# A change to a kernel

A Trainium2 kernel in raw Bass. Each change is traced through the code before it is run; then its result is given, and at the end why.

## The inputs

From the reference program:

~~~python
D_MODEL = 1024
BATCH = 1
SEQ = 256
DEPTH = 2
N_MIXERS = 2
MIX_WIDTH = D_MODEL
MEM_TOKENS = 256
MEM_HEADS = 4
MEM_WIDTH = MIX_WIDTH // 4
MEM_HEAD_DIM = MEM_WIDTH // MEM_HEADS
MAIN_WIDTH = MIX_WIDTH - MEM_WIDTH
ML_HEADS = 4
ML_HEAD_DIM = MAIN_WIDTH // ML_HEADS
ML_CHUNK = 64
CONV_WIDTH = 4
MLA_HEADS = 6
MLA_NOPE = 128
MLA_ROPE = 64
MLA_QK = MLA_NOPE + MLA_ROPE
MLA_V = MAIN_WIDTH // MLA_HEADS
Q_LORA = 384
KV_LORA = 128
ROPE_THETA = 10000.0
Q_BLOCK = 128
D_FF = 3584
N_EXPERTS = 8
TOP_K = 2
EPS = 1e-6
ML_IN = 4 * MAIN_WIDTH + 2 * ML_HEADS + MEM_WIDTH
MLA_IN = Q_LORA + KV_LORA + MLA_ROPE + MEM_WIDTH
kernel_name = "hybrid_mlstm_mla_memory_moe"
_drawn_inputs = setup_inputs
def setup_inputs(seed: int = 0) -> dict:
    key = jax.random.key(seed)
    ks = iter(jax.random.split(key, 48))
    f32 = jnp.float32
    nrm = lambda shape, fan_in: jax.random.normal(next(ks), shape, f32) * fan_in ** -0.5
    gain = lambda n: 1.0 + 0.02 * jax.random.normal(next(ks), (n,), f32)
    x = jax.random.normal(next(ks), (BATCH, SEQ, D_MODEL), f32)
    mem = jax.random.normal(next(ks), (BATCH, MEM_TOKENS, D_MODEL), f32)
    offset = jax.random.randint(next(ks), (BATCH, 1), 0, 1024, dtype=jnp.int32)
    positions = offset + jnp.arange(SEQ, dtype=jnp.int32)[None, :]
    return {
        "x": x, "mem": mem, "positions": positions,
        "mem_norm": gain(D_MODEL), "w_mem_kv": nrm((D_MODEL, 2 * MEM_WIDTH), D_MODEL),
        "ln_mix0": gain(D_MODEL), "w_in0": nrm((D_MODEL, ML_IN), D_MODEL),
        "conv_w0": nrm((CONV_WIDTH, 2 * MAIN_WIDTH), CONV_WIDTH),
        "b_i0": 0.1 * jax.random.normal(next(ks), (ML_HEADS,), f32),
        "b_f0": 3.0 + 0.1 * jax.random.normal(next(ks), (ML_HEADS,), f32),
        "h_norm0": gain(ML_HEAD_DIM), "mq_norm0": gain(MEM_HEAD_DIM), "mk_norm0": gain(MEM_HEAD_DIM),
        "w_out0": nrm((MIX_WIDTH, D_MODEL), MIX_WIDTH),
        "ln_ffn0": gain(D_MODEL), "w_gate0": nrm((D_MODEL, D_FF), D_MODEL),
        "w_up0": nrm((D_MODEL, D_FF), D_MODEL), "w_down0": nrm((D_FF, D_MODEL), D_FF),
        "ln_mix1": gain(D_MODEL), "w_in1": nrm((D_MODEL, MLA_IN), D_MODEL),
        "cq_norm1": gain(Q_LORA), "ckv_norm1": gain(KV_LORA),
        "w_uq1": nrm((Q_LORA, MLA_HEADS * MLA_QK), Q_LORA),
        "w_ukv1": nrm((KV_LORA, MLA_HEADS * (MLA_NOPE + MLA_V)), KV_LORA),
        "q_norm1": gain(MLA_QK), "k_norm1": gain(MLA_QK),
        "mq_norm1": gain(MEM_HEAD_DIM), "mk_norm1": gain(MEM_HEAD_DIM),
        "w_out1": nrm((MIX_WIDTH, D_MODEL), MIX_WIDTH),
        "ln_ffn1": gain(D_MODEL), "w_router1": nrm((D_MODEL, N_EXPERTS), D_MODEL),
        "we_gate1": nrm((N_EXPERTS, D_MODEL, D_FF), D_MODEL),
        "we_up1": nrm((N_EXPERTS, D_MODEL, D_FF), D_MODEL),
        "we_down1": nrm((N_EXPERTS, D_FF, D_MODEL), D_FF),
    }
def setup_inputs(seed=0):
    import zlib
    import numpy as np
    out = dict(_drawn_inputs(seed))
    spreads = {}
    factors = {'mem_norm': 3.296,
     'b_i0': 64.0,
     'mq_norm0': 8.0,
     'mk_norm0': 4.388,
     'ln_mix1': 3.004,
     'cq_norm1': 4.691,
     'ckv_norm1': 3.122,
     'q_norm1': 2.763,
     'k_norm1': 4.873,
     'mq_norm1': 8.0,
     'mk_norm1': 8.0,
     'ln_ffn1': 4.959}
    for name, (base, spread) in spreads.items():
        noise = np.random.default_rng([zlib.crc32(name.encode()), seed]).standard_normal(out[name].shape)
        drawn = base * np.exp(spread * noise) if base else spread * noise
        out[name] = __import__('jax').numpy.asarray(drawn.astype(out[name].dtype))
    for name, factor in factors.items():
        out[name] = (out[name] * factor).astype(out[name].dtype)
    return out
~~~

## The kernel

This version passes the check below. Parts that the changes do not touch are left out, as marked.

~~~python
from contextlib import ExitStack
import concourse.bass as bass
from concourse import mybir
F32 = mybir.dt.float32
F32R = mybir.dt.float32r
I32 = mybir.dt.int32
ALU = mybir.AluOpType
ACT = mybir.ActivationFunctionType
AX = mybir.AxisListType.X
P = 128
EPS = 1e-6
ROPE_THETA = 10000.0
# ... lines 13 to 19 left out
RAW_SLOTS = 6
# ... lines 21 to 31 left out
):
    _, S, D = x.shape
    TB = S // P
    KD = D // P
# ... lines 36 to 51 left out
    NE = w_router1.shape[1]
    FF = w_gate0.shape[1]
    FC = 512
    NF = FF // FC
    FB = FC // P
    NU_MAX = 3
    UNITS = NE + NU_MAX
    assert (S, D, MD, LD, AH, QL) == (256, 1024, 64, 192, 6, 384) and FF % FC == 0
    with ExitStack() as ctx:
        sem_of = {}
        def sem(name):
            if name not in sem_of:
                sem_of[name] = ctx.enter_context(nc.semaphore(name))
            return sem_of[name]
        def sb(name, shape, dt=F32, scope=ctx):
            return scope.enter_context(nc.sbuf_tensor(name, shape, dt))
        B = [ctx.enter_context(nc.psum_tensor(f"bank{i}", [P, 512], F32)) for i in range(8)]
# ... lines 69 to 74 left out
        xr = sb("xr", [P, TB, D])
        ident = sb("ident", [P, P])
        ones = sb("ones", [P, P])
        upto = sb("upto", [P, 2, P])
        before = sb("before", [P, P])
        negmask = sb("negmask", [P, 3, P])
# ... lines 81 to 86 stand in the diff
        convw = sb("convw", [P, TAPS * QKB])
        hnorm_bc = sb("hnorm_bc", [P, LD])
        qrope_bc = sb("qrope_bc", [P, ROPE])
        krope_bc = sb("krope_bc", [P, ROPE])
# ... lines 91 to 98 stand in the diff
        stat = sb("stat", [P, 5, 40])
        kmT = sb("kmT", [P, 2, S])
        vm = sb("vm", [P, TB, MEMW])
        small = sb("small", [P, 64])
        msmall = sb("msmall", [P, 4, TB * MH])
        rows, at = {}, 0
# ... lines 105 to 109 left out
        G = {name: a for name, (a, _) in rows.items()}
        y = xr
        qmT = sb("qmT", [P, 2, S])
        part = ExitStack()
# ... lines 114 to 125 left out
        part = ExitStack()
# ... lines 127 to 140 left out
        part = ExitStack()
        with part:
            aT_hi = sb("aT_hi", [P, FB, S], F32R, scope=part)
            aT_lo = sb("aT_lo", [P, FB, S], F32R, scope=part)
            silu_g = sb("silu_g", [P, FB * S], scope=part)
            act_f = sb("act_f", [P, FB * S], scope=part)
            ys_hi = sb("ys_hi", [P, D], F32R, scope=part)
# ... lines 148 to 167 stand in the diff
        x_rows = nc.dram_tensor("x_rows", [S + P, D], F32, kind="Internal").ap()
# ... lines 169 to 198 left out
        first, chunks = chunks, chunks_b
# ... lines 200 to 210 left out
        C_MOE = C_IN1 + len(chunks)
        sizes = {i: s for i, (s, _) in enumerate(first)} | {C_IN1 + i: s for i, (s, _) in enumerate(chunks)}
        straight = {i: v for i, (_, v) in enumerate(first)} | {C_IN1 + i: v for i, (_, v) in enumerate(chunks)}
        UP, DOWN = (KD // 2, FC), (2, D)
# ... lines 215 to 225 left out
        TERMS = ((0, 0), (0, 1), (1, 0))
        xT = (xT_hi, xT_lo)
        wS = (w_hi, w_lo)
        aT = (aT_hi, aT_lo)
        F = lambda ap: ap.bitcast(F32)
# ... lines 231 to 233 left out
        TILE_OUT0, TILE_IN1, TILE_OUT1 = 5, 7, 15
        tile_bank = lambda t, tb: B[4 + 2 * (t % 2) + tb]
        def copied(t):
            return t + 1 if t <= TILE_OUT0 else t
# ... lines 238 to 272 left out
                def step(c, f, last=None, more=more):
                    for w in (gate, up):
                        for j in range(2):
                            fetch(c, UP, w(j, f), more)
                            c += 1
                    if last is not None:
                        for j in range(2):
                            fetch(c, DOWN, down(j, last), more)
                            c += 1
# ... lines 282 to 317 left out
            sp.wait_ge(sem("units_known"), 1)
# ... lines 319 to 327 left out
        def _(pool):
            n = 0
            def step(ins):
                nonlocal n
                n += 1
                ins.then_inc(sem("pool_step"), 1)
# ... lines 334 to 349 left out
            pool.wait_ge(sem("pool_step"), n)
# ... lines 351 to 356 stand in the diff
            for j in range(HALF):
                freq = float(ROPE_THETA ** (-j / HALF))
                step(pool.memset(angle[:, 0, :, j:j + 1], freq))
# ... lines 360 to 367 stand in the diff
            for rows in (x_rows, h_rows):
                pool.dma_start(rows[S:S + P, :], y_out[:, :]).then_inc(sem("scattered"), 16)
            pool.wait_ge(sem("x_rows_here"), 16)
# ... lines 371 to 374 left out
            for u in range(NE - 1):
                pool.wait_ge(sem("slots_known"), u + 2)
                pool.wait_ge(sem("gather_psum"), 2 * u + 2)
                pool.indirect_dma_start(xg[:, :], None, x_rows,
                                        bass.IndirectOffsetOnAxis(ap=rows_next[:, 0:1], axis=0)).then_inc(
# ... lines 380 to 386 left out
            pool.dma_start(h[:, :, :], tokens(h_rows)).then_inc(sem("h_back"), 16)
        @block.tensor
        def _(pe):
            def mm(o, a, b, start, stop, **kw):
                return pe.matmul(o, a, b, start=start, stop=stop, skip_group_check=True, **kw)
            def transpose_rows(src, nk, bank0=0, normed=None, after=None):
                for t in range(TB):
                    if after is not None:
                        pe.wait_ge(sem(after[0]), after[1] + t + 1)
                    if normed is not None:
                        pe.wait_ge(sem("rows_normed"), normed + t + 1)
                    for k in range(0, nk, 2):
                        for kk in (k, k + 1):
                            last = pe.transpose(B[bank0 + k // 2][:, (kk - k) * S + t * P:(kk - k) * S + (t + 1) * P],
                                                src(t, kk), ident[:, :])
                        if t == TB - 1:
                            last.then_inc(sem("xT_psum"), 1)
            def keep_busy(n, bank):
                for _ in range(n):
                    pe.transpose(B[bank][:, 0:P], ident[:, :], ident[:, :])
# ... lines 407 to 431 left out
                            pe.wait_ge(sem("xT_ready"), ready + turn_order[ks[k0] // 2])
# ... lines 433 to 443 left out
                    pe.wait_ge(sem("tile_evacuated"), copied(t - 2))
# ... lines 445 to 448 left out
                pe.wait_ge(sem("tile_evacuated"), copied(t - 2))
# ... lines 450 to 467 left out
            pe.wait_ge(sem("xT_ready"), 2)
            columns(full(C_MEM, 512), 512, B[0:2], ready=0)
            pe.wait_ge(sem("xT_ready"), 6)
            proj(full(C_GM, 264), 264, ready=4)
            def gates_turned():
                pe.wait_ge(sem("tile_evacuated"), 1)
# ... lines 474 to 579 left out
            pe.wait_ge(sem("tile_evacuated"), 3)
# ... lines 581 to 592 left out
                        pe.wait_ge(sem("xT_ready"), ready + max(j + 1, 2))
# ... lines 594 to 647 left out
                pe.wait_ge(sem("tile_evacuated"), copied(TILE_IN1))
# ... lines 649 to 653 left out
            pe.wait_ge(sem("tile_evacuated"), copied(TILE_IN1 + 1))
# ... lines 655 to 664 left out
            pe.wait_ge(sem("tile_evacuated"), copied(TILE_IN1 + 7))
# ... lines 666 to 744 left out
            pe.wait_ge(sem("xT_ready"), 23)
            values(2)
            probs_turned(4)
# ... lines 748 to 786 stand in the diff
                pe.wait_ge(sem("turned"), u + 1)
                pe.wait_ge(sem("slots_known"), u + 1)
                turn(u + 1)
# ... lines 790 to 799 left out
            def e_in(c, which, more):
                for j in range(4):
                    pe.wait_ge(lo_ready, 2 * c + j + 1 + 2 * more)
                    w = [split_piece(x, c + j // 2, UP, j % 2) for x in wS]
                    for i in range(2):
                        k = 2 * j + i
                        for a, b in TERMS:
                            last = mm(B[which][:, :], xT[a][:, k, 0:P], w[b][:, i, :],
                                      start=(k == 0 and (a, b) == (0, 0)), stop=(k == KD - 1 and (a, b) == TERMS[-1]))
                    last.then_inc(piece_used, 1)
            def e_turn(n):
                pe.wait_ge(sem("eact_done"), n + 1)
# ... lines 812 to 825 left out
            def back(v):
                pe.wait_ge(sem("ys_ready"), 2 * v + 2)
                pe.wait_ge(sem("onehotT_ready"), v + 1)
                for t in range(TB):
                    for half in range(2):
                        if t:
                            pe.wait_ge(sem("h_added"), 4 * v + half + 1)
                        for n, ys in enumerate((ys_hi, ys_lo)):
# ... lines 834 to 844 stand in the diff
                def e_step(i, start):
                    c, m = C_MOE + 4, more + 6 * i
                    pe.wait_ge(sem("esilu_done"), n0 + i + 1)
# ... lines 848 to 864 left out
                    return
# ... lines 866 to 877 stand in the diff
            pe.wait_ge(sem("units_known"), 1)
# ... lines 879 to 884 stand in the diff
        def _(act):
            steps = [0]
            def step(ins):
                steps[0] += 1
                ins.then_inc(sem("act_step"), 1)
            def settle():
                act.wait_ge(sem("act_step"), steps[0])
            done = [0]
            def split_high(p, shape, more=0, lap=0):
# ... lines 894 to 898 left out
                act.activation(split_piece(w_hi, c, shape, half), raw_piece(c, shape, half), ACT.Copy).then_inc(hi_ready, 1)
# ... lines 900 to 903 left out
            def sumsq(rows_t, col, junk):
                return act.activation(junk, rows_t, ACT.Square, accum_out=stat[:, 0, col:col + 1])
            def norm_rows(halves_there):
                name, counts = halves_there
                for half in range(2):
                    for t in range(TB):
                        if half == 0:
                            act.wait_ge(sem(name), counts[t])
                        else:
                            rows_added[0] += 1
                            act.wait_ge(sem("rows_added"), rows_added[0])
                        r = slice(half * 512, (half + 1) * 512)
                        sumsq(h[:, t, r], 2 * t + half, xr[:, t, r]).then_inc(sem("sumsq_ready"), 1)
            rows_added = [0]
            def high_T(nk, base, gain, bank0=0, after=None, k0=0):
                for b in range(nk // 2):
                    act.wait_ge(sem("xT_psum"), base + b + 1)
                    if after is not None:
                        act.wait_ge(piece_used, after + b + 1)
                    for kk in range(2):
                        k = 2 * b + kk
                        ins = act.activation(xT_hi[:, k0 + k, :], B[bank0 + b][:, kk * S:(kk + 1) * S], ACT.Copy,
                                             scale=1.0 if gain is None else gains[:, gain + k:gain + k + 1])
                    ins.then_inc(sem("xT_hi_ready"), 1)
# ... lines 928 to 933 left out
                sumsq(mem_rows[t], t, flat3(xT_hi[:, :, :])[:, t * D:(t + 1) * D]).then_inc(sem("sumsq_ready"), 1)
            for t in range(TB):
                act.wait_ge(sem("x_here"), 16 * TB)
                sumsq(h[:, t, :], TB + t, xr[:, t, :]).then_inc(sem("sumsq_ready"), 1)
# ... lines 938 to 952 left out
            ins.then_inc(sem("tile_evacuated"), 1)
# ... lines 954 to 1006 left out
                ins.then_inc(sem("tile_evacuated"), 1)
# ... lines 1008 to 1011 left out
                ins.then_inc(sem("tile_evacuated"), 1)
# ... lines 1013 to 1040 left out
            norm_rows(("tile_evacuated", (copied(TILE_OUT0),) * TB))
# ... lines 1042 to 1088 left out
            ins.then_inc(sem("tile_evacuated"), 1)
            act.wait_ge(sem("tile_evacuated"), copied(TILE_IN1))
# ... lines 1091 to 1102 left out
            ins.then_inc(sem("tile_evacuated"), 1)
# ... lines 1104 to 1113 left out
                ins.then_inc(sem("tile_evacuated"), 1)
                act.wait_ge(sem("tile_evacuated"), copied(TILE_IN1 + 2 + t))
# ... lines 1116 to 1128 left out
                ins.then_inc(sem("tile_evacuated"), 1)
                act.wait_ge(sem("tile_evacuated"), copied(TILE_IN1 + 5 + t))
# ... lines 1131 to 1140 left out
            def turned(dst, src, n, **kw):
# ... lines 1142 to 1156 left out
            def probs_turned(hd):
                act.wait_ge(sem("pT_psum"), hd + 1)
                act.activation(pT[:, hd, :], B[4 + hd % 4][:, 0:384], ACT.Copy).then_inc(sem("pT_ready"), 1)
# ... lines 1160 to 1182 left out
            high_T(2, 24, None, bank0=3, k0=2)
            splits_to(2 * C_OUT1 + 5)
# ... lines 1185 to 1195 stand in the diff
                    for kk in range(4):
                        k = 4 * b + kk
                        ins = act.activation(xT_hi[:, k, 0:P], B[b][:, kk * P:(kk + 1) * P], ACT.Copy,
                                             scale=gains[:, G["ffn1"] + k:G["ffn1"] + k + 1])
                    ins.then_inc(sem("gather_hi"), 1)
            def e_silu(c, more, n):
# ... lines 1202 to 1219 stand in the diff
                for j in range(8, 12):
                    split_high(p0 + j, UP, more, lap)
# ... lines 1222 to 1240 left out
                if last:
                    act.wait_ge(sem("rows_turned"), u - (NE - 1) + 1)
                    act.activation(onehotT[:, :], B[3][:, 0:S], ACT.Copy).then_inc(sem("onehotT_ready"), 1)
                act.wait_ge(piece_used, 2 * (C_MOE + FFN_CHUNKS + more))
                if not last:
                    act.wait_ge(sem("scattered"), 16 * u + 32)
                for half in range(2):
                    act.activation((ys_hi if last else y_out)[:, half * 512:(half + 1) * 512], B[4 + half][:, :], ACT.Copy,
# ... lines 1249 to 1257 stand in the diff
            act.wait_ge(sem("units_known"), 1)
            for j in range(NU_MAX):
                n_over = act.value_load(unit_i[0:1, 3:4], min_val=0, max_val=NU_MAX)
                with act.If(n_over > j):
                    for i in range(4):
# ... lines 1263 to 1269 stand in the diff
            steps = [0]
            def step(ins):
                steps[0] += 1
                ins.then_inc(sem("dve_step"), 1)
            def settle():
                dve.wait_ge(sem("dve_step"), steps[0])
            def chain(ins):
                step(ins)
                settle()
            done = [0]
            def split_low(p, shape, more=0):
                c, half = p // 2, p % 2
                dve.wait_ge(hi_ready, p + 1 + 2 * more)
                dve.tensor_tensor(split_piece(w_lo, c, shape, half), raw_piece(c, shape, half),
                                  F(split_piece(w_hi, c, shape, half)), ALU.subtract).then_inc(lo_ready, 1)
# ... lines 1285 to 1300 left out
            def norm_rows():
                sums[0] += 2 * TB
                dve.wait_ge(sem("sumsq_ready"), sums[0])
                chain(dve.tensor_reduce(stat[:, 3, 0:TB], stat[:, 0, 0:2 * TB].rearrange("p (t a) -> p t a", t=TB), AX, ALU.add))
                chain(dve.tensor_scalar(stat[:, 1, 0:TB], stat[:, 3, 0:TB], 1.0 / D, EPS, ALU.mult, ALU.add))
                rsqrt(TB)
                for t in range(TB):
                    dve.tensor_scalar(xr[:, t, :], h[:, t, :], stat[:, 4, t:t + 1], None, ALU.mult).then_inc(
                        sem("rows_normed"), 1)
            def low_T(nk, base, gain, bank0=0, k0=0):
                for b in range(nk // 2):
                    dve.wait_ge(sem("xT_hi_ready"), base + b + 1)
                    for kk in range(2):
                        k = 2 * b + kk
                        ins = dve.scalar_tensor_tensor(
                            out=xT_lo[:, k0 + k, :], in0=B[bank0 + b][:, kk * S:(kk + 1) * S],
                            scalar=1.0 if gain is None else gains[:, gain + k:gain + k + 1],
                            in1=F(xT_hi[:, k0 + k, :]), op0=ALU.mult, op1=ALU.subtract)
                    ins.then_inc(sem("xT_ready"), 1)
            for n in range(2):
                dve.wait_ge(sem("sumsq_ready"), TB * (n + 1))
                variance(TB, D, n * TB)
                rsqrt(TB, n * TB)
                for t in range(TB):
                    src, dst = (mem_rows[t], mem_rows[t]) if n == 0 else (h[:, t, :], xr[:, t, :])
                    dve.tensor_scalar(dst, src, stat[:, 4, n * TB + t:n * TB + t + 1], None, ALU.mult).then_inc(
                        sem("rows_normed"), 1)
# ... lines 1328 to 1343 left out
            dve.wait_ge(sem("tile_evacuated"), 1)
# ... lines 1345 to 1443 left out
                dve.wait_ge(sem("tile_evacuated"), 4 + t)
# ... lines 1445 to 1486 left out
            for i, shift in ((2, 0.0), (3, 0.25)):
# ... lines 1488 to 1494 left out
                                                   op0=ALU.mult, op1=ALU.add))
# ... lines 1496 to 1503 stand in the diff
                (g0, g1) = (qrope_bc[:, a * HALF:(a + 1) * HALF].unsqueeze(1).to_broadcast([P, TB, HALF]) for a in range(2))
# ... lines 1505 to 1509 left out
            def add_tile(t, c, half):
                for tb in range(TB):
# ... lines 1512 to 1518 left out
                    if half:
                        ins.then_inc(sem("rows_added"), 1)
                if not half:
                    ins.then_inc(sem("tile_evacuated"), 1)
# ... lines 1523 to 1580 left out
                        sem("rows_added" if half else "half_added"), 1)
# ... lines 1582 to 1584 left out
            dve.wait_ge(sem("sumsq_ready"), sums[0])
# ... lines 1586 to 1602 left out
            dve.wait_ge(sem("tile_evacuated"), copied(TILE_IN1 + 1))
# ... lines 1604 to 1633 left out
            dve.wait_ge(sem("tile_evacuated"), copied(TILE_IN1 + 4))
# ... lines 1635 to 1650 left out
            dve.wait_ge(sem("tile_evacuated"), copied(TILE_IN1 + 7))
# ... lines 1652 to 1703 left out
            low_T(2, 25, None, bank0=0, k0=4)
            splits_to(2 * (C_OUT1 + 3) + 1)
# ... lines 1706 to 1786 stand in the diff
                    for kk in range(4):
                        k = 4 * b + kk
                        ins = dve.scalar_tensor_tensor(
                            out=xT_lo[:, k, 0:P], in0=B[b][:, kk * P:(kk + 1) * P],
                            scalar=gains[:, G["ffn1"] + k:G["ffn1"] + k + 1], in1=F(xT_hi[:, k, 0:P]),
                            op0=ALU.mult, op1=ALU.subtract)
# ... lines 1793 to 1801 stand in the diff
                dve.scalar_tensor_tensor(out=rows_next[:, :], in0=token, scalar=-1.0, in1=no_token[:, :], op0=ALU.add,
                                         op1=ALU.add).then_inc(sem("slots_known"), 1)
            def scaled(u, v):
                dve.wait_ge(sem("turned"), u + 1)
                for half in range(2):
                    dve.wait_ge(sem("ys_hi"), 2 * v + half + 1)
                    dve.scalar_tensor_tensor(out=ys_lo[:, half * 512:(half + 1) * 512], in0=B[4 + half][:, :],
                                             scalar=gslot[:, 0:1], in1=F(ys_hi[:, half * 512:(half + 1) * 512]),
                                             op0=ALU.mult, op1=ALU.subtract).then_inc(sem("ys_ready"), 1)
# ... lines 1811 to 1816 left out
                                          h[:, t, half * 512:(half + 1) * 512], ALU.add).then_inc(sem("h_added"), 1)
# ... lines 1818 to 1824 stand in the diff
                                  F(aT_hi[:, :, 0:P]), ALU.subtract).then_inc(sem("eaT_ready"), 1)
            def unit(u, last=False):
                more, n0, p0 = FFN_CHUNKS * u, NF * u, 2 * C_MOE
# ... lines 1828 to 1856 left out
                for j in (0, 1):
                    split_low(p0 + 2 * FFN_CHUNKS + j, UP, more)
                gathered(u + 1)
# ... lines 1860 to 1870 stand in the diff
                with dve.If(n_over > j):
                    mark(NE + j)
# ... lines 1873 to 1905 left out
~~~

## The check

Each version is built for the chip and then run in the instruction-level simulator with its race detector on. The run must end, and the outputs must be finite and agree with the reference within bounds. A version can fail by a data race, a semaphore race, a deadlock, NaN or inf, wrong values, a read of memory that it has not written, or a refusal by the build. The simulator fills memory that was never written with NaN and refuses most reads of bytes that still belong to an earlier tile. The race detector takes semaphore waits and drains, with what follows from them, as order. Queue order serves between TensorE's matmuls and transposes, except in the row-tile case below; on another engine it does not order a compute instruction's write after an earlier compute instruction's read, whatever the distance. It also counts as data races, when nothing orders them, two engines on one PSUM bank and 32-partition quadrant, reads included; two matmuls from different row tiles of one tiling mode into one bank and quadrant; and two Pool instructions in which different Q7 cores both read or both write the same 16 partitions, the cores being counted from each operand's start partition. A wait on an engine's compute instruction covers its earlier compute instructions. Most reads of SBUF or PSUM bytes last written under another tensor's name are refused, padding included.

## Change 1, to the kernel above

~~~diff
--- before.py
+++ after.py
@@ -81,6 +81,7 @@
         iota = sb("iota", [P, P])
         row_no = sb("row_no", [P, TB + 1])
         earlier = sb("earlier", [P, NE, NE])
+        nth = sb("nth", [P, NU_MAX, NE])
         gain_rows = sb("gain_rows", [P, P])
         gains = sb("gains", [P, P])
         conv_rows = sb("conv_rows", [TAPS * QKB, P])
@@ -91,8 +92,7 @@
         gate_bias = sb("gate_bias", [LH, 2])
         pos_i = sb("pos_i", [P, TB], I32)
         w_router = sb("w_router", [P, KD, NE])
-        wr_hi = sb("wr_hi", [P, KD, NE], F32R)
-        wr_lo = sb("wr_lo", [P, KD, NE], F32R)
+        wr_gain = sb("wr_gain", [P, KD, NE])
         cos = sb("cos", [P, TB, HALF])
         sin = sb("sin", [P, TB, HALF])
         q_cs = sb("q_cs", [P, TB, 2, 2, HALF])
@@ -148,20 +148,21 @@
             ys_lo = sb("ys_lo", [P, D], F32R, scope=part)
             onehot = sb("onehot", [P, TB, P], F32R, scope=part)
             onehotT = sb("onehotT", [P, S], F32R, scope=part)
-            lgT = sb("lgT", [NE, S], scope=part)
             lg = sb("lg", [P, TB, NE], scope=part)
             rt = sb("rt", [P, 16, TB, NE], scope=part)
-            cmp = sb("cmp", [P, 3, TB, NE, NE], scope=part)
+            cmp = sb("cmp", [P, TB, NE, 2 * NE], scope=part)
             posc = sb("posc", [P, TB + 1, NE], scope=part)
             tab = sb("tab", [P, UNITS, 3, TB], scope=part)
-            cur = sb("cur", [P, 4, TB], scope=part)
-            over = sb("over", [P, 8, NE], scope=part)
+            cur = sb("cur", [P, 5, TB], scope=part)
+            over = sb("over", [P, 2, NE], scope=part)
+            sel = sb("sel", [P, NU_MAX, NE], scope=part)
             unit_f = sb("unit_f", [1, 4], scope=part)
             unit_i = sb("unit_i", [1, 4], I32, scope=part)
-            gslot = sb("gslot", [P, 1], scope=part)
+            gslot = sb("gslot", [P, 2], scope=part)
+            extra = sb("extra", [P, 3, NU_MAX, TB, NE], scope=part)
             xg = sb("xg", [P, D], scope=part)
             y_out = sb("y_out", [P, D], scope=part)
-            slot = sb("slot", [P, 2], scope=part)
+            slot = sb("slot", [P, 3], scope=part)
             no_token = sb("no_token", [P, 1], scope=part)
             rows_next = sb("rows_next", [P, 1], I32, scope=part)
             rows_now = sb("rows_now", [P, 1], I32, scope=part)
@@ -351,6 +352,8 @@
             step(pool.affine_select(out=negmask[:, 0:3:2, :], in_=negmask[:, 0:3:2, :], compare_op=ALU.is_ge,
                                     fill=NEG, base=0, pattern=[[0, 2], [-1, P]], channel_multiplier=1))
             fill(earlier[:, :, :], 1.0, [[1, NE], [-1, NE]], -1, 0, ALU.is_ge, 0.0)
+            for j in range(NU_MAX):
+                step(pool.memset(nth[:, j, :], float(j + 1)))
             fill(headsel[:, :, :], 0.0, [[-1, LH], [0, P]], 0, 1, ALU.not_equal, 1.0)
             step(pool.memset(vA[:, :, :, LD:LD + 2], 1.0))
             step(pool.memset(qk_in[:, :, :, 0:TAPS - 1], 0.0))
@@ -360,8 +363,8 @@
             pool.wait_ge(sem("pool_step"), n)
             pool.memset(small[:, 0:2], 0.0).then_inc(sem("consts_ready"), 1)
             tokens = lambda rows: rows[0:S, :].rearrange("(b p) d -> p b d", p=P)
-            pool.wait_ge(sem("rows_normed"), 8)
-            pool.dma_start(tokens(x_rows), xr[:, :, :]).then_inc(sem("x_rows_here"), 16)
+            pool.wait_ge(sem("rows_added"), 3 * TB)
+            pool.dma_start(tokens(x_rows), h[:, :, :]).then_inc(sem("x_rows_here"), 16)
             pool.dma_start(tokens(h_rows), h[:, :, :]).then_inc(sem("h_rows_here"), 16)
             pool.memset(y_out[:, :], 0.0).then_inc(sem("y_cleared"), 1)
             pool.wait_ge(sem("y_cleared"), 1)
@@ -748,39 +751,39 @@
             values(3)
             proj(full(C_OUT1, 512), 512, ready=22, between=last_heads, turn_order=(2, 3, 4, 1))
             proj(full(C_OUT1 + 2, 512), 512, rows_first=True)
-            transpose_rows(lambda t, k: h[:, t, k * P:(k + 1) * P], KD, after=("rows_added", 2 * TB))
-            wr = (wr_hi, wr_lo)
-            keep_busy(24, 6)
-            for k in range(KD):
-                if k % 2 == 0:
-                    pe.wait_ge(sem("xT_ready"), 26 + k // 2 + 1)
-                for a, b in TERMS:
-                    last = mm(B[4][0:NE, 0:S], wr[a][:, k, :], xT[b][:, k, :],
-                              k == 0 and (a, b) == (0, 0), k == KD - 1 and (a, b) == TERMS[-1])
-            last.then_inc(sem("logits_psum"), 1)
-            pe.wait_ge(sem("logits_copied"), 1)
+            hT = (act_f, silu_g)
             for t in range(TB):
-                last = pe.transpose(B[5][:, S + t * NE:S + (t + 1) * NE], lgT[:, t * P:(t + 1) * P], ident[0:NE, 0:NE])
-            last.then_inc(sem("logits_psum"), 1)
-            keep_busy(10, 6)
-            pe.wait_ge(sem("routed"), 1)
+                pe.wait_ge(sem("rows_added"), 2 * TB + t + 1)
+                for k in range(KD):
+                    last = pe.transpose(B[2 * t + k // 4][:, (k % 4) * P:(k % 4 + 1) * P], h[:, t, k * P:(k + 1) * P], ident[:, :])
+                    if k % 4 == 3:
+                        last.then_inc(sem("router_psum"), 1)
+            for t in range(TB):
+                pe.wait_ge(sem("router_first"), t + 1)
+                pe.wait_ge(sem("router_second"), t + 1)
+                for k in range(KD):
+                    last = mm(B[4 + t][:, 0:NE], hT[t][:, k * P:(k + 1) * P], wr_gain[:, k, :], k == 0, k == KD - 1)
+                last.then_inc(sem("logits_psum"), 1)
+            keep_busy(20, 6)
+            pe.wait_ge(sem("routed"), TB)
             mask = rt[:, 5]
             mm(B[5][:, 0:NE], before[:, :], mask[:, 0, :], True, True)
             mm(B[5][:, NE:2 * NE], ones[:, :], mask[:, 0, :], True, False)
             mm(B[5][:, NE:2 * NE], before[:, :], mask[:, 1, :], False, True)
             mm(B[5][:, 2 * NE:3 * NE], ones[:, :], mask[:, 0, :], True, False)
             mm(B[5][:, 2 * NE:3 * NE], ones[:, :], mask[:, 1, :], False, True).then_inc(sem("slots_psum"), 1)
-            def gather(u):
+            def gather(u, rows):
                 pe.wait_ge(sem("onehot_ready"), u + 1)
                 for k in range(KD):
                     for t in range(TB):
-                        last = mm(B[k // 4][:, (k % 4) * P:(k % 4 + 1) * P], xr[:, t, k * P:(k + 1) * P],
+                        last = mm(B[k // 4][:, (k % 4) * P:(k % 4 + 1) * P], rows[:, t, k * P:(k + 1) * P],
                                   F(onehot[:, t, :]), t == 0, t == TB - 1)
                     if k % 4 == 3:
                         last.then_inc(sem("gather_psum"), 1)
             def turn(u):
+                pe.wait_ge(sem("cur_ready"), u + 1)
                 for t in range(TB):
-                    last = mm(B[3][:, S:S + 2], F(onehot[:, t, :]), cur[:, 2:4, t], t == 0, t == TB - 1)
+                    last = mm(B[3][:, S:S + 3], F(onehot[:, t, :]), cur[:, 2:5, t], t == 0, t == TB - 1)
                 last.then_inc(sem("turn_psum"), 1)
             def turn_next(u):
                 pe.wait_ge(sem("onehot_ready"), u + 2)
@@ -834,11 +837,11 @@
                             last = mm(B[6 + half][:, :], onehotT[:, t * P:(t + 1) * P],
                                       ys[:, half * 512:(half + 1) * 512], n == 0, n == 1)
                         last.then_inc(sem("back_psum"), 1)
-            def start_unit(u):
-                gather(u)
-                turn(u)
+            def start_unit(u, first=False):
+                gather(u, h if first else xr)
                 pe.wait_ge(sem("gather_ready"), 2 * u + 2)
                 e_in(C_MOE, 0, FFN_CHUNKS * u)
+                turn(u)
             def unit(u, last=False):
                 more, n0 = FFN_CHUNKS * u, NF * u
                 e_in(C_MOE + 2, 1, more)
@@ -866,12 +869,8 @@
                 pe.wait_ge(sem("gather_ready"), 2 * u + 4)
                 e_in(C_MOE + FFN_CHUNKS, 0, more)
                 pe.wait_ge(sem("y_scaled"), 2 * u + 2)
-            keep_busy(12, 6)
-            gather(0)
-            turn(0)
-            keep_busy(22, 6)
-            pe.wait_ge(sem("gather_ready"), 2)
-            e_in(C_MOE, 0, 0)
+            keep_busy(6, 6)
+            start_unit(0, first=True)
             with pe.Fori(0, NE - 1) as u:
                 unit(u)
             unit(NE - 1, last=True)
@@ -879,6 +878,7 @@
             for j in range(NU_MAX):
                 n_over = pe.value_load(unit_i[0:1, 3:4], min_val=0, max_val=NU_MAX)
                 with pe.If(n_over > j):
+                    pe.wait_ge(sem("rows_kept"), TB)
                     start_unit(NE + j)
                     unit(NE + j, last=True)
         @block.scalar
@@ -1185,11 +1185,18 @@
             probs_turned(5)
             high_T(2, 25, None, bank0=0, k0=4)
             splits_to(2 * (C_MOE + 1) + 1)
-            norm_rows(("tile_evacuated", (copied(TILE_OUT1),) * TB))
-            high_T(KD, 26, G["ffn1"])
-            act.wait_ge(sem("top_diff"), 1)
-            act.activation(rt[:, 8, :, 0:1], rt[:, 7, :, 0:1], ACT.Exp).then_inc(sem("top_exp"), 1)
-            act.activation(small[:, 63:64], iota[:, 0:1], ACT.Silu)
+            act.wait_ge(sem("tile_evacuated"), copied(TILE_OUT1))
+            for t in range(TB):
+                sumsq(h[:, t, 0:512], 2 * t, xr[:, t, 0:512]).then_inc(sem("sumsq_ready"), 1)
+            for t in range(TB):
+                act.wait_ge(sem("router_psum"), 2 * t + 1)
+                act.activation((act_f, silu_g)[t][:, 0:512], B[2 * t][:, :], ACT.Copy).then_inc(sem("router_first"), 1)
+            for t in range(TB):
+                act.wait_ge(sem("rows_added"), 2 * TB + t + 1)
+                sumsq(h[:, t, 512:1024], 2 * t + 1, xr[:, t, 512:1024]).then_inc(sem("sumsq_ready"), 1)
+            act.wait_ge(sem("sumsq_ready"), 8 * TB)
+            for t in range(TB):
+                act.activation(xr[:, t, :], h[:, t, :], ACT.Copy).then_inc(sem("rows_kept"), 1)
             def gathered(u):
                 for b in range(2):
                     act.wait_ge(sem("gather_psum"), 2 * u + b + 1)
@@ -1202,18 +1209,20 @@
                 act.wait_ge(piece_used, 2 * (c + more))
                 if n is not None:
                     act.wait_ge(sem("eact_done"), n)
-                act.activation(silu_g[:, 0:FC], B[0][:, :], ACT.Silu).then_inc(sem("esilu_done"), 1)
+                act.activation(silu_g[:, 0:FC], B[0][:, :], ACT.Silu, scale=gslot[:, 1:2]).then_inc(sem("esilu_done"), 1)
             def e_high(n):
                 act.wait_ge(sem("eaT_psum"), n + 1)
                 act.activation(aT_hi[:, :, 0:P], B[2][:, :].rearrange("p (q s) -> p q s", q=FB), ACT.Copy).then_inc(
                     sem("eaT_hi"), 1)
             def keep_gate(u):
                 act.wait_ge(sem("slots_known"), u + 1)
-                act.activation(gslot[:, :], slot[:, 0:1], ACT.Copy).then_inc(sem("turned"), 1)
+                act.activation(gslot[:, :], slot[:, 0:2], ACT.Copy).then_inc(sem("turned"), 1)
             def unit(u, last=False):
                 more, lap, n0, p0 = FFN_CHUNKS * u, NF * u, NF * u, 2 * C_MOE
                 for j in (4, 5):
                     split_high(p0 + j, UP, more, lap)
+                keep_gate(u)
+                act.wait_ge(sem("turned"), u + 1)
                 e_silu(C_MOE + 2, more, None)
                 for j in (6, 7):
                     split_high(p0 + j, UP, more, lap)
@@ -1249,9 +1258,10 @@
                                    scale=gslot[:, 0:1]).then_inc(sem("ys_hi" if last else "y_scaled"), 1)
                 if not last:
                     act.wait_ge(sem("y_scaled"), 2 * u + 2)
-                    keep_gate(u + 1)
             gathered(0)
-            keep_gate(0)
+            act.wait_ge(sem("top_diff"), 1)
+            act.activation(rt[:, 8, :, 0:1], rt[:, 7, :, 0:1], ACT.Exp).then_inc(sem("top_exp"), 1)
+            act.activation(small[:, 63:64], iota[:, 0:1], ACT.Silu)
             with act.Fori(0, NE - 1) as u:
                 unit(u)
             unit(NE - 1, last=True)
@@ -1263,7 +1273,6 @@
                         split_high(2 * C_MOE + i, UP, FFN_CHUNKS * (NE + j), NF * (NE + j))
                     gathered(NE + j)
                     act.wait_ge(sem("ys_hi"), 2 * j + 2)
-                    keep_gate(NE + j)
                     unit(NE + j, last=True)
         @block.vector
         def _(dve):
@@ -1496,8 +1505,8 @@
                 if shift:
                     chain(dve.tensor_scalar(angle[:, i], angle[:, i], HALF_PI, None, ALU.add))
                 chain(dve.tensor_scalar(angle[:, i], angle[:, i], PI_BOUND, -PI_BOUND, ALU.min, ALU.max))
-            chain(dve.tensor_copy(wr_hi[:, :, :], w_router[:, :, :]))
-            dve.tensor_tensor(wr_lo[:, :, :], w_router[:, :, :], F(wr_hi[:, :, :]), ALU.subtract).then_inc(
+            dve.tensor_tensor(wr_gain[:, :, :], w_router[:, :, :],
+                              gains[:, G["ffn1"]:G["ffn1"] + KD].unsqueeze(2).to_broadcast([P, KD, NE]), ALU.mult).then_inc(
                 sem("angles_ready"), 1)
             def rope_tables():
                 dve.wait_ge(sem("rope_ready"), 2)
@@ -1706,81 +1715,90 @@
             add_tile(TILE_OUT1, C_OUT1, 0)
             splits_to(2 * (C_MOE + 1) + 1)
             add_tile(TILE_OUT1 + 1, C_OUT1 + 2, 1)
+            for t in range(TB):
+                dve.wait_ge(sem("router_psum"), 2 * t + 2)
+                dve.tensor_copy((act_f, silu_g)[t][:, 512:1024], B[2 * t + 1][:, :]).then_inc(sem("router_second"), 1)
+            def route(t):
+                dve.wait_ge(sem("logits_psum"), t + 1)
+                chain(dve.tensor_copy(lg[:, t, :], B[4 + t][:, 0:NE]))
+                own = lg[:, t, :].unsqueeze(2).to_broadcast([P, NE, NE])
+                other = lg[:, t, :].unsqueeze(1).to_broadcast([P, NE, NE])
+                above, equal = cmp[:, t, :, 0:NE], cmp[:, t, :, NE:2 * NE]
+                step(dve.tensor_tensor(equal, other, own, ALU.is_equal))
+                step(dve.tensor_tensor(above, other, own, ALU.is_gt))
+                settle()
+                chain(dve.tensor_tensor(equal, equal, earlier[:, :, :], ALU.mult))
+                chain(dve.tensor_reduce(rt[:, 0, t, :], cmp[:, t], AX, ALU.add))
+                dve.tensor_scalar(rt[:, 5, t, :], rt[:, 0, t, :], 1.5, None, ALU.is_lt).then_inc(sem("routed"), 1)
+            for t in range(TB):
+                route(t)
+            step(dve.tensor_scalar(rt[:, 1], rt[:, 0], 0.0, None, ALU.is_equal))
+            step(dve.tensor_scalar(rt[:, 2], rt[:, 0], 1.0, None, ALU.is_equal))
+            settle()
+            dve.wait_ge(sem("routed"), TB)
+            dve.wait_ge(sem("slots_psum"), 1)
+            chain(dve.tensor_copy(posc[:, :, :].rearrange("p t e -> p (t e)"), B[5][:, 0:3 * NE]))
+            for t in range(TB):
+                ins = dve.tensor_scalar(onehot[:, t, :], iota[:, :], posc[:, t, 0:1], rt[:, 5, t, 0:1],
+                                        ALU.is_equal, ALU.mult)
+            ins.then_inc(sem("onehot_ready"), 1)
+            step(dve.tensor_tensor(rt[:, 3], rt[:, 1], lg[:, :, :], ALU.mult))
+            step(dve.tensor_tensor(rt[:, 4], rt[:, 2], lg[:, :, :], ALU.mult))
             sums[0] += 2 * TB
             dve.wait_ge(sem("sumsq_ready"), sums[0])
             chain(dve.tensor_reduce(stat[:, 3, 36:36 + TB], stat[:, 0, 0:2 * TB].rearrange("p (t a) -> p t a", t=TB), AX,
                                     ALU.add))
             chain(dve.tensor_scalar(stat[:, 1, 36:36 + TB], stat[:, 3, 36:36 + TB], 1.0 / D, EPS, ALU.mult, ALU.add))
             rsqrt(TB, 36)
-            low_T(KD, 26, G["ffn1"])
-            for t in range(TB):
-                dve.tensor_scalar(xr[:, t, :], h[:, t, :], stat[:, 4, 36 + t:37 + t], None, ALU.mult).then_inc(
-                    sem("rows_normed"), 1)
-            dve.wait_ge(sem("logits_psum"), 1)
-            dve.tensor_copy(lgT[:, :], B[4][0:NE, 0:S]).then_inc(sem("logits_copied"), 1)
-            dve.wait_ge(sem("logits_psum"), 2)
-            for t in range(TB):
-                step(dve.tensor_scalar(lg[:, t, :], B[5][:, S + t * NE:S + (t + 1) * NE], stat[:, 4, 36 + t:37 + t], None,
-                                       ALU.mult))
-            settle()
-            for t in range(TB):
-                own = lg[:, t, :].unsqueeze(2).to_broadcast([P, NE, NE])
-                other = lg[:, t, :].unsqueeze(1).to_broadcast([P, NE, NE])
-                step(dve.tensor_tensor(cmp[:, 0, t], other, own, ALU.is_gt))
-                step(dve.tensor_tensor(cmp[:, 1, t], other, own, ALU.is_equal))
-            settle()
-            for t in range(TB):
-                step(dve.tensor_tensor(cmp[:, 1, t], cmp[:, 1, t], earlier[:, :, :], ALU.mult))
-            settle()
-            chain(dve.tensor_tensor(cmp[:, 2], cmp[:, 0], cmp[:, 1], ALU.add))
-            chain(dve.tensor_reduce(rt[:, 0], cmp[:, 2], AX, ALU.add))
-            step(dve.tensor_scalar(rt[:, 1], rt[:, 0], 0.0, None, ALU.is_equal))
-            step(dve.tensor_scalar(rt[:, 2], rt[:, 0], 1.0, None, ALU.is_equal))
-            settle()
-            step(dve.tensor_tensor(rt[:, 3], rt[:, 1], lg[:, :, :], ALU.mult))
-            step(dve.tensor_tensor(rt[:, 4], rt[:, 2], lg[:, :, :], ALU.mult))
-            dve.tensor_tensor(rt[:, 5], rt[:, 1], rt[:, 2], ALU.add).then_inc(sem("routed"), 1)
-            settle()
+            scale = stat[:, 4, 36:36 + TB]
+            step(dve.tensor_copy(cur[:, 3, :], scale))
+            step(dve.tensor_copy(cur[:, 4, :], row_no[:, 0:TB]))
             chain(dve.tensor_tensor(rt[:, 6], rt[:, 4], rt[:, 3], ALU.subtract))
-            dve.tensor_reduce(rt[:, 7, :, 0], rt[:, 6], AX, ALU.add).then_inc(sem("top_diff"), 1)
-            dve.wait_ge(sem("top_exp"), 1)
-            chain(dve.tensor_scalar(rt[:, 9, :, 0:1], rt[:, 8, :, 0:1], 1.0, None, ALU.add))
-            chain(dve.reciprocal(rt[:, 9, :, 0:1], rt[:, 9, :, 0:1]))
-            chain(dve.tensor_tensor(rt[:, 10, :, 0:1], rt[:, 8, :, 0:1], rt[:, 9, :, 0:1], ALU.mult))
-            for t in range(TB):
-                step(dve.tensor_scalar(rt[:, 11, t, :], rt[:, 1, t, :], rt[:, 9, t, 0:1], None, ALU.mult))
-            settle()
-            for t in range(TB):
-                step(dve.scalar_tensor_tensor(out=rt[:, 12, t, :], in0=rt[:, 2, t, :], scalar=rt[:, 10, t, 0:1],
-                                              in1=rt[:, 11, t, :], op0=ALU.mult, op1=ALU.add))
-            dve.wait_ge(sem("slots_psum"), 1)
-            chain(dve.tensor_copy(posc[:, :, :].rearrange("p t e -> p (t e)"), B[5][:, 0:3 * NE]))
-            for n, src in enumerate((posc[:, 0:TB, :], rt[:, 5], rt[:, 12])):
-                step(dve.tensor_copy(tab[:, 0:NE, n, :].rearrange("p e t -> p t e"), src))
-            chain(dve.tensor_copy(cur[:, 3, :], row_no[:, 0:TB]))
+            chain(dve.tensor_reduce(rt[:, 7, :, 1], rt[:, 6], AX, ALU.add))
+            dve.tensor_tensor(rt[:, 7, :, 0], rt[:, 7, :, 1], scale, ALU.mult).then_inc(sem("top_diff"), 1)
+            def gate_weights():
+                dve.wait_ge(sem("top_exp"), 1)
+                chain(dve.tensor_scalar(rt[:, 9, :, 0:1], rt[:, 8, :, 0:1], 1.0, None, ALU.add))
+                chain(dve.reciprocal(rt[:, 9, :, 0:1], rt[:, 9, :, 0:1]))
+                chain(dve.tensor_tensor(rt[:, 10, :, 0:1], rt[:, 8, :, 0:1], rt[:, 9, :, 0:1], ALU.mult))
+                for t in range(TB):
+                    step(dve.tensor_scalar(rt[:, 11, t, :], rt[:, 1, t, :], rt[:, 9, t, 0:1], None, ALU.mult))
+                settle()
+                for t in range(TB):
+                    step(dve.scalar_tensor_tensor(out=rt[:, 12, t, :], in0=rt[:, 2, t, :], scalar=rt[:, 10, t, 0:1],
+                                                  in1=rt[:, 11, t, :], op0=ALU.mult, op1=ALU.add))
+                settle()
+                for n, src in enumerate((posc[:, 0:TB, :], rt[:, 5], rt[:, 12])):
+                    step(dve.tensor_copy(tab[:, 0:NE, n, :].rearrange("p e t -> p t e"), src))
+                settle()
+                current(0)
+            def current(u):
+                dve.tensor_copy(cur[:, 0:3, :].unsqueeze(1), tab[:, bass.ds(u, 1), :, :]).then_inc(sem("cur_ready"), 1)
             def mark(u):
-                dve.tensor_copy(cur[:, 0:3, :].unsqueeze(1), tab[:, bass.ds(u, 1), :, :]).then_inc(sem("cur_ready"), 1)
+                current(u)
                 dve.wait_ge(sem("cur_ready"), u + 1)
                 for t in range(TB):
                     ins = dve.tensor_scalar(onehot[:, t, :], iota[:, :], cur[:, 0, t:t + 1], cur[:, 1, t:t + 1],
                                             ALU.is_equal, ALU.mult)
                 ins.then_inc(sem("onehot_ready"), 1)
-            settle()
-            mark(0)
-            chain(dve.tensor_scalar(over[:, 0, :], posc[:, TB, :], float(P), None, ALU.is_gt))
-            chain(dve.tensor_tensor_scan(over[:, 1, :], ones[:, 0:NE], over[:, 0, :], 0.0, ALU.mult, ALU.add))
-            step(dve.tensor_scalar(rt[:, 13], posc[:, 0:TB, :], -float(P), None, ALU.add))
-            step(dve.tensor_copy(unit_f[:, 3:4], over[0:1, 1, NE - 1:NE]))
-            for j in range(NU_MAX):
-                chain(dve.tensor_scalar(over[:, 2, :], over[:, 1, :], float(j + 1), None, ALU.is_equal))
-                chain(dve.tensor_tensor(over[:, 2, :], over[:, 2, :], over[:, 0, :], ALU.mult))
-                sel = over[:, 2, :].unsqueeze(1).to_broadcast([P, TB, NE])
+            def extra_units():
+                chain(dve.tensor_scalar(over[:, 0, :], posc[:, TB, :], float(P), None, ALU.is_gt))
+                step(dve.tensor_scalar(rt[:, 13], posc[:, 0:TB, :], -float(P), None, ALU.add))
+                chain(dve.tensor_tensor_scan(over[:, 1, :], ones[:, 0:NE], over[:, 0, :], 0.0, ALU.mult, ALU.add))
+                step(dve.tensor_copy(unit_f[:, 3:4], over[0:1, 1, NE - 1:NE]))
+                per_unit = lambda ap: ap.unsqueeze(1).to_broadcast([P, NU_MAX, NE])
+                chain(dve.tensor_tensor(sel[:, :, :], nth[:, :, :], per_unit(over[:, 1, :]), ALU.is_equal))
+                chain(dve.tensor_tensor(sel[:, :, :], sel[:, :, :], per_unit(over[:, 0, :]), ALU.mult))
                 for n, src in enumerate((rt[:, 13], rt[:, 5], rt[:, 12])):
-                    chain(dve.tensor_tensor(rt[:, 14], src, sel, ALU.mult))
-                    chain(dve.tensor_reduce(tab[:, NE + j, n, :], rt[:, 14], AX, ALU.add))
-                chain(dve.tensor_tensor(over[:, 3, :], over[:, 2, :], iota[:, 0:NE], ALU.mult))
-                chain(dve.tensor_reduce(unit_f[:, j:j + 1], over[0:1, 3, :], AX, ALU.add))
-            dve.tensor_copy(unit_i[:, :], unit_f[:, :]).then_inc(sem("units_known"), 1)
+                    for t in range(TB):
+                        step(dve.tensor_tensor(extra[:, n, :, t, :], per_unit(src[:, t, :]), sel[:, :, :], ALU.mult))
+                settle()
+                for n in range(3):
+                    step(dve.tensor_reduce(tab[:, NE:NE + NU_MAX, n, :], extra[:, n], AX, ALU.add))
+                settle()
+                chain(dve.tensor_tensor(extra[:, 0, :, 0, :], sel[:, :, :], per_unit(iota[:, 0:NE]), ALU.mult))
+                chain(dve.tensor_reduce(unit_f[:, 0:NU_MAX], extra[0:1, 0, :, 0, :], AX, ALU.add))
+                dve.tensor_copy(unit_i[:, :], unit_f[:, :]).then_inc(sem("units_known"), 1)
             def gathered(u):
                 for b in range(2):
                     dve.wait_ge(sem("gather_hi"), 2 * u + b + 1)
@@ -1793,9 +1811,9 @@
                     ins.then_inc(sem("gather_ready"), 1)
             def slots(u):
                 dve.wait_ge(sem("turn_psum"), u + 1)
-                dve.tensor_copy(slot[:, :], B[3][:, S:S + 2]).then_inc(sem("slot_copied"), 1)
+                dve.tensor_copy(slot[:, :], B[3][:, S:S + 3]).then_inc(sem("slot_copied"), 1)
                 dve.wait_ge(sem("slot_copied"), u + 1)
-                token = slot[:, 1:2]
+                token = slot[:, 2:3]
                 dve.tensor_scalar(no_token[:, :], token, 0.0, row_no[:, TB:TB + 1], ALU.is_equal, ALU.mult).then_inc(
                     sem("no_token_ready"), 1)
                 dve.wait_ge(sem("no_token_ready"), u + 1)
@@ -1818,7 +1836,8 @@
             def e_product(c, more, n):
                 dve.wait_ge(sem("esilu_done"), n + 1)
                 dve.wait_ge(piece_used, 2 * (c + more))
-                dve.tensor_tensor(act_f[:, 0:FC], B[1][:, :], silu_g[:, 0:FC], ALU.mult).then_inc(sem("eact_done"), 1)
+                dve.scalar_tensor_tensor(out=act_f[:, 0:FC], in0=B[1][:, :], scalar=gslot[:, 1:2], in1=silu_g[:, 0:FC],
+                                         op0=ALU.mult, op1=ALU.mult).then_inc(sem("eact_done"), 1)
             def e_low(n):
                 dve.wait_ge(sem("eaT_hi"), n + 1)
                 dve.tensor_tensor(aT_lo[:, :, 0:P], B[2][:, :].rearrange("p (q s) -> p q s", q=FB),
@@ -1860,11 +1879,13 @@
                 for j in range(2, 6):
                     split_low(p0 + 2 * FFN_CHUNKS + j, UP, more)
             gathered(0)
+            gate_weights()
+            split_low(2 * C_MOE + 4, UP)
             slots(0)
-            for j in (4, 5):
-                split_low(2 * C_MOE + j, UP)
+            split_low(2 * C_MOE + 5, UP)
             with dve.Fori(0, NE - 1) as u:
                 unit(u)
+            extra_units()
             unit(NE - 1, last=True)
             for j in range(NU_MAX):
                 n_over = dve.value_load(unit_i[0:1, 3:4], min_val=0, max_val=NU_MAX)
~~~

### Trace

1. Diff in order.
   - Buffers: `nth` added. `wr_hi`/`wr_lo` become `wr_gain`. `lgT` goes, `cmp` and `over` shrink, and `sel` and `extra` are new. `cur` has 5 rows, `gslot` 2 columns, `slot` 3.
   - Pool: memsets `nth`, waits `rows_added`, and stores `h` to `x_rows`.
   - PE: transposes `h` into B[0..3]; logits go in B[4], B[5]; `gather` takes its rows; `turn` waits `cur_ready`, writes 3 columns and follows `e_in`; `rows_kept` is waited.
   - ACT: sumsq, `router_first`, an `xr` copy, scaled Silu, and `keep_gate` moved to the head of `unit`.
   - DVE: `wr_gain`, `router_second`, `route`, an early onehot, `gate_weights`, `extra_units` after the loop, `slots` and `e_product` changed.

2. Space. `cmp` goes from 1536 to 1024 bytes, `over` from 256 to 64, and `lgT` loses 1024. `wr_*` falls from 512 to 256. The additions are `extra` 576, `sel` 96, `nth` 96 and a few words. The total shrinks.

3. `nth`. Its three memsets are `step`s, so they precede `pool.wait_ge(sem("pool_step"), n)` and `consts_ready`. The DVE reads it only after seven units, and `rows_added` or `slots_known` traffic alone would not order a Pool write. Pool's `x_rows` store and gathers come later in Pool order, though, and each of those seven units consumes Pool's gather for the unit after it, so the chain through PE reaches the DVE. Closed.

4. `wr_gain`: [P,8,8] times a gain column broadcast over 8. PE reads it after `rows_added` 5, a later DVE instruction, which covers it. The load wait for `w_router` and the writer of `gains` are on left-out lines; the old code read `w_router` at this same point, and `low_T` has used `gains` before it.

5. Does Pool's `rows_added` 6 mean a finished `h`? Three second-half additions give TB=2 each: layer-0 output, FFN, layer-1 output. The total is 6, and PE's 2*TB+t+1 gives 5 and 6. Token tile t is complete in both halves then. Later writes to `h` come after Pool's scatters and the use of the store.

6. Router banks. t=0 uses B[0], B[1]; t=1 uses B[2], B[3], four 128-column transposes each. `router_psum` reads 1, 2, 3, 4. ACT waits 1 and 3 and reads B[0], B[2]; DVE waits 2 and 4 and reads B[1], B[3]. PE writes a different bank each time. The last readers of B[0], B[2] and B[3] were `high_T`/`low_T`, and that of B[1] was the DVE's `softmax(5)`; they precede `rows_added` in DVE order.

7. `act_f` and `silu_g` are [P,1024]. ACT writes 0:512 and DVE 512:1024, so every column that PE reads is written under those names. Could the bytes still serve attention tensors in another `part`? `router_psum` follows PE's final projection and the DVE's final addition, which follow those readers. Closed.

8. Logits. `tile_bank(16)` is B[4], B[5], read before `rows_added` 6; PE has waited for 6. Tile 15 read B[6], B[7], so `keep_busy(…, 6)` is clear as well. The rank products in B[5][:,0:24] wait `routed` 2, which follows the DVE's copy of both logit tiles.

9. Routing arithmetic. `cmp[:, t]` is [8,16]: greater in 0:8, earlier equal in 8:16; its sum is the rank. The mask is rank below 1.5. Scaling a row by a positive rsqrt keeps order, so raw logits suffice. The top difference is multiplied by `scale` before Exp. Each dependent DVE pair has `chain` or `settle`; `rt[:,5]` has its wait on `routed`, and `rt[:,3]`, `rt[:,4]` are settled by the later chains.

10. Sum counts: memory 2, x 2, then three norms of 4, giving 16 = 8*TB. ACT's wait for 16 thus covers its junk writes before `xr` is rewritten. The DVE's `sums[0]` advances by 4 as before. `xr` is read by PE only in extra units, behind `rows_kept` 2. Unit 0 reads `h`, and the Pool gathers read `x_rows`, also raw `h`.

11. Is the normalisation restored everywhere? `turn` reads `cur[:, 2:5]` = gate, scale, row number. `slot` columns are 0, 1, 2 and `token` is 2:3. Silu gets `scale=gslot[:,1:2]`; the up product multiplies B[1] by the same scale. `cur[:,3]`, `cur[:,4]` are written once and settled before `current(0)` increments `cur_ready`. Empty slots get scale 0 and gate 0, hence finite zeros.

12. Startup deadlock? DVE sends `top_diff`, runs `gathered(0)`, then needs `top_exp`; ACT runs its `gathered(0)`, then Exp. DVE reaches `cur_ready` 1. PE's `e_in(C_MOE)` needs four low pieces, already made by `splits_to`, then runs `turn(0)`. DVE's `split_low` of piece 4 needs ACT's piece 4, which precedes `keep_gate(0)`. Then `slots(0)` gives `slots_known` 1, releasing `turned` 1. No cycle.

13. Middle unit u=3. ACT splits pieces 4, 5, then waits `slots_known` 4, supplied during DVE's unit 2. That used PE's `turn(3)`, behind `turned` 3 from ACT's unit 2. PE's next turn waits `turned` 4, now produced at this unit's head. DVE overwrites `slot` only after that turn, so ACT's read of `slot` is ordered.

14. Does writing `gslot` race with earlier readers? DVE's `e_product` feeds PE's down matmuls, which ACT awaits by `piece_used` before scaling; ACT's own scaling reads are awaited through `y_scaled`. In extra units `ys_hi` 2j+2 covers ACT, while DVE's `scaled` precedes the next `slots` on DVE. New DVE reads of `gslot` wait `esilu_done`, issued after `turned`.

15. `cur` and `onehot` reuse. `mark(1)` comes after `slots(0)`, whose `turn_psum` shows both gather and turn finished. `mark(1)` waits `cur_ready` 2; `current(0)` supplied 1. In B[3], columns 256:259 lie beside 0:256, used for onehotT only in last units. ACT's read there is awaited by `back` through `onehotT_ready`, ahead of the next turn.

16. `extra_units`. `extra[:,n,:,t,:]` is [P,3,8]; reducing [P,3,2,8] gives [P,3,2], matching `tab[:,8:11,n,:]`. The reuse of `extra[:,0]` follows `settle`. `unit_f[0:3]` and column 3 are filled before `unit_i`. PE and ACT wait `units_known` after unit 7, which DVE does not gate on them. SP's wait sits after left-out fetch lines. DVE's own `value_load` follows unit 7's cross-engine waits, which cover the write.

17. For an extra unit, PE's `e_in` precedes `turn(NE+j)`, while ACT makes four high pieces first. DVE's split order there is left out, as are lines of its `unit`. The printed code shows no cycle.

18. Forecast. The riskiest new access is the changed life of `gslot`, now read by DVE in every product. `esilu_done` after `turned` closes the read, and `piece_used` with `y_scaled` closes the overwrite. Residual doubt lies in the left-out DVE order around extra slots. A pass is expected.

Verdict before the run: it passes the check (chance of passing: 77 in 100).

### Result

The version passed the check. It also gave the right result on a Trainium2 chip.

## Why change 1 passed

A near version deadlocked:

~~~text
DeadlockException: Deadlock detected!
simulate(): machine quiescent with 30 timeline(s) still parked — deadlock:
  core 0 I-3380: parked on SemWait { wait: SyncWait { sync_type: semaphore, id: 181, ant_name: Some("gather_ready"), wait_mode: sem_ge_imm, wait_value: Some(2), wait_reg: None }, receive_overhead_ns: 12 }
  core 0 I-5912: parked on SemWait { wait: SyncWait { sync_type: semaphore, id: 195, ant_name: Some("sumsq_ready"), wait_mode: sem_ge_imm, wait_value: Some(20), wait_reg: None }, receive_overhead_ns: 8 }
[cut]
~~~

From that version to this one:

~~~diff
--- before.py
+++ after.py
@@ -1195,5 +1195,5 @@
                 act.wait_ge(sem("rows_added"), 2 * TB + t + 1)
                 sumsq(h[:, t, 512:1024], 2 * t + 1, xr[:, t, 512:1024]).then_inc(sem("sumsq_ready"), 1)
-            act.wait_ge(sem("sumsq_ready"), 10 * TB)
+            act.wait_ge(sem("sumsq_ready"), 8 * TB)
             for t in range(TB):
                 act.activation(xr[:, t, :], h[:, t, :], ACT.Copy).then_inc(sem("rows_kept"), 1)
@@ -1222,4 +1222,6 @@
                 for j in (4, 5):
                     split_high(p0 + j, UP, more, lap)
+                keep_gate(u)
+                act.wait_ge(sem("turned"), u + 1)
                 e_silu(C_MOE + 2, more, None)
                 for j in (6, 7):
@@ -1257,10 +1259,8 @@
                 if not last:
                     act.wait_ge(sem("y_scaled"), 2 * u + 2)
-                    keep_gate(u + 1)
             gathered(0)
             act.wait_ge(sem("top_diff"), 1)
             act.activation(rt[:, 8, :, 0:1], rt[:, 7, :, 0:1], ACT.Exp).then_inc(sem("top_exp"), 1)
             act.activation(small[:, 63:64], iota[:, 0:1], ACT.Silu)
-            keep_gate(0)
             with act.Fori(0, NE - 1) as u:
                 unit(u)
@@ -1274,5 +1274,4 @@
                     gathered(NE + j)
                     act.wait_ge(sem("ys_hi"), 2 * j + 2)
-                    keep_gate(NE + j)
                     unit(NE + j, last=True)
         @block.vector
~~~

The wait most easily broken is ACT's `act.wait_ge(sem("sumsq_ready"), 8 * TB)`. With TB = 2 it needs 16. The printed counts give 2 for `mem`, 2 for `x` and three norms of 4, exactly 16; the middle norms' lines are partly left out.

The near version waited for `10 * TB` = 20. I-5912 is parked on `sumsq_ready` 20. ACT stood there before `gathered(0)`, so `gather_hi` never came, the vector engine's `gathered(0)` could not send `gather_ready`, and I-3380, PE's `pe.wait_ge(sem("gather_ready"), 2 * u + 2)` at u = 0, stayed parked on 2. The rule comes from the code and the message: a wait above the total of increments never ends.

The moved `keep_gate` guards a second place. The near version called `keep_gate(0)` before the loop, waiting for `slots_known` 1. The vector engine sends that in `slots(0)`, after `split_low(2 * C_MOE + 4, UP)`, which needs ACT's high piece 4, made inside `unit(0)`. That is likely a cycle too, hidden behind the first stop and not run alone. Now `split_high` of pieces 4 and 5 precedes `keep_gate(u)`, and `turned` orders the new `gslot` read in Silu. The chip run was also right.

The trace in hindsight. The forecast was right. Step 10 decided it with "giving 16 = 8*TB", the very count the near version missed. Step 12 closed the other risk, since ACT's piece 4 "precedes `keep_gate(0)`". Steps 4, 7, 10, 12, 13 and 17 rested partly on left-out lines: the load and gain waits, the scopes of earlier tensors, the middle norms, `splits_to`, and the vector engine's order inside `unit`. The pass settles these for the executed path. Whether the test input enters an extra unit is not printed, so the doubt in step 17 stays open if it does not.

To carry over. When a wait on a running count is added or code around it is restructured, total every increment that can come before it. When a wait moves across a split loop, check that the other engine's path to its increment needs nothing issued after it.
